# A change to a kernel

A Trainium2 kernel in Tile. Each change is traced through the code before it is run; then its result is given, and at the end why.

## The inputs

From the reference program:

~~~python
D_MODEL = 1024
BATCH = 1
SEQ = 256
DEPTH = 2
CHUNK = 64
Q_BLOCK = 128
D_MIX = D_MODEL
D_FF = 2816
CONV_K = 4
EPS = 1e-6
ROPE_THETA = 10000.0
GDN_HEADS = 4
GDN_DK = 64
GDN_DV = 64
GDN_QK_W = GDN_HEADS * GDN_DK
GDN_W = GDN_HEADS * GDN_DV
DIFF_HEADS = 4
DIFF_DH = 32
DIFF_DV = 2 * DIFF_DH
DIFF_QK_W = 2 * DIFF_HEADS * DIFF_DH
DIFF_W = DIFF_HEADS * DIFF_DV
SSD_HEADS = 4
SSD_P = 64
SSD_N = 128
SSD_G = 2
SSD_W = SSD_HEADS * SSD_P
MLSTM_HEADS = 4
MLSTM_DH = 64
MLSTM_W = MLSTM_HEADS * MLSTM_DH
IN_SPLITS = (GDN_QK_W, GDN_QK_W, GDN_W, GDN_W, GDN_HEADS, GDN_HEADS,
             DIFF_QK_W, DIFF_QK_W, DIFF_W,
             SSD_W, SSD_W + 2 * SSD_G * SSD_N, SSD_HEADS,
             MLSTM_W, MLSTM_W, MLSTM_W, MLSTM_W, MLSTM_HEADS, MLSTM_HEADS)
IN_COLS = sum(IN_SPLITS)
_first_inputs = first_inputs
_narrow_inputs = first_inputs
HEAD_DIM = 64
RET_HEADS = 4
RET_DK = 64
RET_DV = 128
DIL_HEADS = 4
SB_HEADS = 4
IN_WIDTH = sum(IN_SIZES)
BLOCK = 128
def setup_inputs(seed=0):
    out = dict(first_inputs(seed))
    for name, value in second_inputs(seed + 1).items():
        if name != "x":
            out[name + "_2"] = value
    return out
def setup_inputs(seed=0):
    import zlib
    import numpy as np
    out = dict(_drawn_inputs(seed))
    spreads = {}
    factors = {'b_ada_2': 2.992}
    for name, (base, spread) in spreads.items():
        noise = np.random.default_rng([zlib.crc32(name.encode()), seed]).standard_normal(out[name].shape)
        drawn = base * np.exp(spread * noise) if base else spread * noise
        out[name] = jnp.asarray(drawn.astype(out[name].dtype))
    for name, factor in factors.items():
        out[name] = (out[name] * factor).astype(out[name].dtype)
    return out
~~~

## The kernel

This version passes the check below. Parts that the changes do not touch are left out, as marked.

~~~python
import bisect
import itertools
import math
from contextlib import ExitStack
import numpy as np
import concourse.bass as bass
import concourse.tile as tile
from concourse import mybir
from concourse._compat import with_exitstack
F32 = mybir.dt.float32
F32R = mybir.dt.float32r
AF = mybir.ActivationFunctionType
# ... lines 13 to 16 left out
P = 128
D = 1024
S = 256
DFF = 2816
KD = D // P
KF = DFF // P
LAYERS = 2
EPS = 1e-6
LN_EPS = 1e-5
NEG = -1e30
ALPHA = (2.0 * LAYERS) ** 0.25
UNIT = 1024
NW = 6
NRAW = 4
# ... lines 31 to 44 stand in the diff
    le = i[:, None] <= i[None, :]
    c = {}
    c["u128"] = le
    c["ubd"] = le & same
    c["bd"] = same
    j = np.arange(64)
    c["ust"] = (i[:, None] % 64) <= j[None, :]
    c["eye64"] = (i[:, None] % 64) == j[None, :]
    c["mski"] = np.where((i[:, None] % 64) <= j[None, :], 0.0, NEG)
    lv = []
    for b in (1, 2, 4, 8, 16, 32):
        r, q = (i[:, None] % 64) // b, j[None, :] // b
        lv.append((r % 2 == 1) & (q == r - 1))
# ... lines 58 to 68 left out
def _block2_consts():
# ... lines 70 to 84 left out
    for h in range(4):
        lg = np.log1p(-np.exp2(-5.0 - h))
        dec.append(np.where(diff >= 0, np.exp(lg * np.maximum(diff, 0)), 0.0) * 0.125)
    c["rdec"] = np.concatenate(dec, 1)
    d = (P + i)[:, None] - tt[None, :]
    mult = (d <= 128).astype(int) + (d % 4 == 0) + (d % 16 == 0)
    with np.errstate(divide="ignore"):
        c["dmul"] = np.where((d >= 0) & (mult > 0), np.log(np.maximum(mult, 1)), NEG)
# ... lines 93 to 96 left out
def _pack(c):
    off, cols, n = {}, [], 0
    for k, v in c.items():
        v = np.asarray(v, np.float32)
        off[k] = (n, v.shape[1])
        cols.append(v)
# ... lines 103 to 108 left out
class Clock:
# ... lines 110 to 114 left out
    def region(ap):
        (ps, pn), free = ap.ap[0], ap.ap[1:]
        p, f = divmod(ap.offset, ps) if ps else (0, ap.offset)
        return p, p + pn, f, f + sum(s * (n - 1) for s, n in free) + 1
    def ready(self, ap, eng):
        a = self.region(ap)
        return max((t - LATENCY.get(eng, 0.12) * (e == eng) for b, t, e in self.wrote.get(ap.tensor.name, ())
                    if b[0] < a[1] and a[0] < b[1] and b[2] < a[3] and a[2] < b[3]), default=0.0)
    def tile(self, name, tag, bufs):
# ... lines 124 to 126 left out
        h.append(name)
    def place(self, eng, t, d):
# ... lines 129 to 132 left out
        for i, (s, e) in enumerate(iv):
# ... lines 134 to 140 left out
    def op(self, eng, d, outs, ins, after=0.0):
# ... lines 142 to 147 left out
        for a in outs:
            w = self.wrote.setdefault(a.tensor.name, [])
            r = self.region(a)
            w[:] = [x for x in w if not (r[0] <= x[0][0] and x[0][1] <= r[1] and r[2] <= x[0][2] and x[0][3] <= r[3])]
            w.append((r, end, eng))
# ... lines 153 to 176 left out
class View:
# ... lines 178 to 184 left out
    offset = property(lambda self: self.like.offset)
# ... lines 186 to 204 left out
class Pool:
    def __init__(self, prog, name, bufs=1, plan=None):
        self.prog, self.name, self.bufs, self.rings, self.plan, self.opened = prog, name, bufs, {}, plan, None
    def tile(self, shape, dt, tag, bufs):
        t = Tile(self.prog.psum if tag in Program.banks else self, f"{tag}#{next(self.prog.names)}", shape, dt, tag, bufs)
        t.pool.rings.setdefault(tag, []).append(t)
# ... lines 211 to 216 left out
        self.before, self.after, self.start, self.end, self.rank = {}, [], 0.0, 0.0, 0.0
class Program:
# ... lines 219 to 235 left out
    def add(self, eng, run, occ=0.0, done=0.0, size=0):
        op = Op(len(self.ops), eng, run, occ, done, size)
        self.ops.append(op)
        return op
    def after(self, op, first, lag=None):
# ... lines 241 to 244 left out
    def pool(self, name, bufs, ctx):
        p = Pool(self, name, bufs, PLANS.get(name))
        self.pools.append(p)
# ... lines 248 to 263 left out
    def rooms(self):
        for op in self.ops:
            for v in op.ins + op.outs:
                if not v.tile.ops or v.tile.ops[-1] is not op:
                    v.tile.ops.append(op)
        hosts, placed = {}, {c: [] for c in CELLS}
        for p in sorted(self.pools, key=lambda p: p.plan == "mix"):
            for tag, ring in p.rings.items():
                ring = sorted((t for t in ring if t.ops), key=lambda t: t.ops[0].i)
                if p.plan == "mix" or not ring:
                    continue
                n = max(t.bufs for t in ring)
                last = {b: [None] for b in range(n)}
                for t in ring:
                    self.slot(t, last)
                    if p.plan:
                        t.cell, t.at = p.plan[tag][t.slot]
                        placed[t.cell].append(t)
        for p in self.pools:
            if p.plan == "mix":
# ... lines 284 to 307 left out
    def pack(self, t, placed, recent):
        first, last, best = t.ops[0].i, t.ops[-1].i, None
        for c in ROOMS[t.dt]:
            near = [u for u in placed[c] if u.ops[0].i <= last and u.ops[-1].i >= first - 2000]
            for at in sorted({0, *(u.at + u.size for u in near)}):
                if at + t.size > CELLS[c]:
                    continue
                over = [u for u in near if u.at < at + t.size and at < u.at + u.size]
                if any(u.ops[-1].i >= first for u in over):
                    continue
# ... lines 318 to 320 left out
        if best is not None:
            _, t.cell, t.at = best
            placed[t.cell].append(t)
        return best is not None
    def slot(self, t, last):
        done = lambda b: last[b][0].ops[-1].i if last[b][0] is not None else -1
        t.slot = min(last, key=done)
        if done(t.slot) >= t.ops[0].i:
            raise ValueError(f"{t.name}: no room, {last[t.slot][0].name} is in use")
        t.gates = last[t.slot][0]
        last[t.slot][0] = t
    def link(self):
# ... lines 333 to 335 left out
                    self.touch(op, v, write)
        for p in self.pools:
            if p.opened is not None:
                for ring in p.rings.values():
                    for t in ring:
                        for op in t.ops:
                            self.after(op, p.opened, 0.0)
                            if op is not p.closed:
                                self.after(p.closed, op, 0.0)
    def touch(self, op, v, write):
        t = v.tile
        r = Clock.region(v)
        held = t
        if t.host is not None:
            held = t.host
            r = (r[0], r[1], r[2] + t.at, r[3] + t.at)
        if write and held.gates is not None:
            g = held.gates
            if g.gate is None:
                g.gate = self.add(None, None)
                for u in g.ops:
                    self.after(g.gate, u)
            self.after(op, g.gate, 0.0)
        keep = []
        for q, o, w in held.seen:
# ... lines 361 to 364 left out
            if not (write and hit and r[0] <= q[0] and q[1] <= r[1] and r[2] <= q[2] and q[3] <= r[3]):
                keep.append((q, o, w))
        keep.append((r, op, write))
# ... lines 368 to 377 left out
    def ranks(self, pe):
        for op in self.ops:
            op.after = []
        for op in self.ops:
            for o, lag in op.before.items():
                o.after.append((op, lag))
# ... lines 384 to 395 left out
    def topo(self, nxt):
# ... lines 397 to 400 left out
        while ready:
            op = ready.pop()
            out.append(op)
            for o, _ in op.after:
                n[o] -= 1
                if not n[o]:
                    ready.append(o)
            if op in nxt:
                o = nxt[op]
                n[o] -= 1
                if not n[o]:
                    ready.append(o)
        assert len(out) == len(self.ops), "a cycle"
        return out
    def place(self):
        free = {e: Timeline() for e in ("pe", "act", "dve", "pool", "sp", "actq", "wire")}
        for op in sorted(self.sorted, key=lambda o: -o.rank):
# ... lines 418 to 420 left out
            if op.eng is None:
                op.start, op.end = t, t
                continue
# ... lines 424 to 430 left out
    def emit(self):
# ... lines 432 to 436 left out
        for _ in range(ROUNDS):
            self.ranks(pe)
            end = self.place()
            self.says.append(round(end, 1))
# ... lines 441 to 444 left out
        with self.tc.manual_schedule(), \
                self.tc.tile_pool(name="psum", bufs=1, space=PSUM, reuse_waits="tile") as self.psum.live, \
                self.tc.tile_pool(name="cells", bufs=1, reuse_waits="tile") as self.cells.live:
            at = {op: i for i, op in enumerate(self.sorted)}
# ... lines 449 to 505 left out
PLANS = {
    "ffn": {"aA": row("A", 1), "aB": row("B", 1), "wLx": row("X", 2), "wHx": row("X", 2, at=2048),
            "rawx": row("R", 2) + row("S", 2), "sg": [("G", 1024), ("G", 0), ("G", 512)], "row": row("S", 2)},
    "mix1": "mix", "mix2": "mix",
    "sc2": {"h": row("G", 1)},
# ... lines 511 to 519 left out
class Engine:
# ... lines 521 to 544 left out
    def cost(self, name, outs, ins, a, k):
# ... lines 546 to 561 left out
        slow = ps or name in ("tensor_tensor", "scalar_tensor_tensor", "tensor_reduce", "transpose", "bn_stats")
# ... lines 563 to 567 left out
class Kern:
    def __init__(self, ctx, tc, a, out):
        self.ctx, self.tc, self.a, self.out = ctx, tc, a, out
        self.clock = Clock()
# ... lines 572 to 576 left out
        self.nraw, self.ada_gen, self.ada_rate, self.ada_due = 0, iter(()), 0.0, 0.0
# ... lines 578 to 580 left out
    def tl(self, pool, shape, tag, dt=F32, **k):
        t = pool.tile(list(shape), dt, tag, k.get("bufs") or pool.bufs)
        self.clock.tile(t.tensor.name, tag, k.get("bufs") or self.nbufs.get(tag, 1))
        return t
    def act(self, out, in_, func, **k):
        if func not in (AF.Exp, AF.Ln, AF.Silu):
            return self.nc.scalar.activation(out, in_, func, **k)
        grp = "silu" if func == AF.Silu else "exp"
        switch = self.last_table is not None and self.last_table[1] != grp
        if switch:
            name = "silu_and_others" if grp == "silu" else "natural_log_exp_and_others"
            self.prog.tables(lambda: self.tc.nc.scalar.preload_act_table_set(name))
        i = self.nc.scalar.activation(out, in_, func, after=self.table_end + (1.4 if switch else 0.0) - 0.12, **k)
        self.table_end = self.nc.scalar.last_end
        self.prog.table_user(i)
        self.last_table = (i, grp)
        return i
# ... lines 598 to 605 left out
    def mul(self, out, a, b, eng=None):
        return self.tt(out, a, b, ALU.mult, eng)
    def add(self, out, a, b, eng=None):
        return self.tt(out, a, b, ALU.add, eng)
    def sub(self, out, a, b, eng=None):
        return self.tt(out, a, b, ALU.subtract, eng)
    def stt(self, out, a, s, b, op0, op1, eng=None, **k):
        return (eng or self.nc.vector).scalar_tensor_tensor(out, a, s, b, op0, op1, **k)
# ... lines 614 to 632 left out
    def unit(self, src, a, n):
# ... lines 634 to 646 left out
        if self.local and ADA_FROM <= next(self.count) < ADA_TO:
            self.ada_due += self.ada_rate
# ... lines 649 to 656 left out
    def unit_cols(self, w, spans):
        n = sum(c for _, c in spans)
# ... lines 659 to 662 left out
        for c0, c in spans:
            self.nc.sync.dma_start(raw.rearrange("p (a n) -> p a n", a=KD)[:, :, o:o + c],
                                   w[:, c0:c0 + c].rearrange("(a p) n -> p a n", p=P))
# ... lines 666 to 670 left out
    def units(self, w, c0, n, kk, k0=0, k1=None):
        k1 = k1 or w.shape[0] // P
        return [(k, self.unit(w[k * P:(k + kk) * P, c0:c0 + n], kk, n)) for k in range(k0, k1, kk)]
    def rowb(self, src, pool=None):
        r = self.tl(pool or self.rows, [P, D], "row", bufs=2) if pool else self.tl(self.rows, [P, D], "row")
        self.nc.sync.dma_start(r, src.unsqueeze(0).to_broadcast([P, D]))
        return r
    def split_T(self, src, dst, nb, trp):
        for g in range(0, nb, 4):
            m = min(4, nb - g)
            p = self.tl(trp, [P, 512], "tr")
            for j in range(m):
                self.tr(p[:, j * P:(j + 1) * P], src[:, (g + j) * P:(g + j + 1) * P])
            pv = p[:, :m * P].rearrange("p (a n) -> p a n", a=m)
            H, L = dst[0][:, g:g + m], dst[1][:, g:g + m]
            self.nc.scalar.copy(H, pv)
            self.sub(L, pv, H.bitcast(F32))
    def tslice(self, hl, t):
        return hl[0][:, :, t * P:(t + 1) * P], hl[1][:, :, t * P:(t + 1) * P]
    def rs_1024(self, t, src2, eps, scale):
# ... lines 691 to 693 left out
        if src2.shape[1] == 2:
            s = self.tl(self.sm, [P, 1], "rs", bufs=4)
            self.add(s, src2[:, 0:1], src2[:, 1:2])
        self.ts(v, s, scale / D, scale * eps, ALU.mult, ALU.add)
        self.pow_rs(r, v)
        return r
    def pre_rms(self, t, row, trp):
        ss = self.tl(self.sm, [P, 2], "ss", bufs=4)
        h = self.tl(self.sc2 if t else self.sc, [P, D], "h")
        for n, c in enumerate(HALVES):
            self.nc.scalar.activation(h[:, c], self.x[t][:, c], AF.Square, accum_out=ss[:, n:n + 1])
        r = self.rs_1024(t, ss, EPS, 1.0)
        for n, c in enumerate(HALVES):
            self.stt(h[:, c], self.x[t][:, c], r, row[:, c], ALU.mult, ALU.mult)
            yield 0.5 if n else 7.5
            self.half_T(h, t, n, trp)
    def half_T(self, h, t, n, trp):
        hl = self.tslice(self.hT, t)
        self.split_T(h[:, HALVES[n]], (hl[0][:, 4 * n:4 * n + 4], hl[1][:, 4 * n:4 * n + 4]), 4, trp)
    def post_rms(self, t, acc, row, res):
        ss = self.tl(self.sm, [P, 2], "ss", bufs=4)
        yg = self.tl(self.sc2 if t else self.sc, [P, D], "h")
        for n, c in enumerate(HALVES):
            self.nc.scalar.activation(self.tl(self.sc, [P, 512], "junk", mybir.dt.bfloat16), acc[n], AF.Square,
                                      accum_out=ss[:, n:n + 1])
            self.mul(yg[:, c], acc[n], row[:, c])
        r = self.rs_1024(t, ss, EPS, 1.0 / (res * res))
        for c in HALVES:
            self.stt(self.x[t][:, c], yg[:, c], r, self.x[t][:, c], ALU.mult, ALU.add)
    def modulate(self, t, src, srow, brow, trp):
        h = self.tl(self.sc2 if t else self.sc, [P, D], "h")
        for n, c in enumerate(HALVES):
            self.mul(h[:, c], src[:, c], srow[:, c])
            self.add(h[:, c], h[:, c], brow[:, c])
            yield 0.9 if n else 9.0
# ... lines 729 to 760 stand in the diff
            big = self.pool("ffn", 1, ctx, reuse_waits="tile")
            pa = self.pool("pa", 4, ctx, space=PSUM, reuse_waits="tile")
            pb = self.pool("pb", 2, ctx, space=PSUM, reuse_waits="tile")
            trp = self.trp
            self.phase = big
            self.lp, nu = big, 2 * (DFF // 512 + 1) * KD // 2 + KF
            self.nrl, self.count, self.nraw = nrl, itertools.count(), -1
            self.nffn += 1
            na, nl = KA // 4, KA // 4 + NLOC
            self.local = iter(["a" if i >= nu - na else "x" if i >= nu - nl or (i % 3 == 2 and i < nu - nl - 8) else ""
                               for i in range(nu)])
            aA = self.tl(big, [P, 2, KA, S], "aA", F32R)
            aB = self.tl(big, [P, 2, KF - KA, S], "aB", F32R)
            for tag in ("wLx", "wHx", "rawx") if self.nffn % 2 else ("rawx", "wLx", "wHx"):
                self.tl(big, [P, UNIT], tag, F32 if tag == "rawx" else F32R, bufs=nrl if tag == "rawx" else NLOC)
# ... lines 776 to 782 stand in the diff
                tk = slice(t * P, (t + 1) * P)
                g, u = self.tl(pa, [P, 512], "pa"), self.tl(pa, [P, 512], "pa")
                sg = self.tl(big, [P, 512], "sg", bufs=3)
                for ps, uu in ((g, us[0]), (u, us[1])):
                    for k0, (H, L) in uu:
                        for kk in range(2):
                            k = k0 + kk
                            self.mm3(ps, (hH[:, k, tk], hL[:, k, tk]), (H[:, kk], L[:, kk]), k == 0, k == KD - 1)
# ... lines 791 to 797 stand in the diff
                nb = n // P
                sgs = []
                for m, w in enumerate((wg, wu)):
                    ps = [self.tl(pa, [P, 512], "pa") for _ in range(nb // 2)]
# ... lines 802 to 807 stand in the diff
                            self.act(sg, q, AF.Silu)
                            sgs.append(sg)
                        else:
                            sg, b = sgs[j], c0 // P + 2 * j
                            self.mul(sg, sg, q)
                            sv = sg.rearrange("p (a n) -> p a n", a=2)
                            H, L = act(b, 2)
                            nc.scalar.copy(H, sv)
                            self.sub(L, sv, H.bitcast(F32))
            acc = [[self.tl(pb, [P, 512], "pb") for _ in range(2)], [self.tl(pa, [P, 512], "pa") for _ in range(2)]]
# ... lines 818 to 822 left out
            self.down(wd, acc, act, lambda t: tail(t, acc[t], trp), STAG)
            self.local = None
    def down(self, w, acc, lT, tail, stagger):
        K = w.shape[0] // P
        def part(us, t):
            for c in range(2):
                cs = HALVES[c]
                for k, (H, L) in us:
                    l = [x[:, 0] for x in lT(k, 1, slice(t * P, (t + 1) * P))]
                    self.mm3(acc[t][c], l, (H[:, 0, cs], L[:, 0, cs]), k == 0, k == K - 1)
        us = []
        for k in range(K):
            us.append((k, self.unit(w[k * P:(k + 1) * P, :], 1, D)))
            if k < K - LAST:
                part(us[-1:], 0)
            if k < K - stagger:
                part(us[-1:], 1)
        part(us[-LAST:], 0)
        self.begin(tail(0), 0)
        for u in us[-stagger:-LAST]:
            part([u], 1)
        part(us[-LAST:], 1)
# ... lines 845 to 856 left out
    def ada_pieces(self):
        nc, last = self.nc, []
        for l in range(LAYERS):
            for m in range(9):
                acc = self.tl(self.adap, [P, D], "aacc")
                for k in range(KD):
                    rv = self.raw()
                    nc.sync.dma_start(rv, self.a["w_ada_2"][l, k * P:(k + 1) * P, m * D:(m + 1) * D])
                    cc = self.cond[:, k:k + 1]
                    if k == 0:
                        self.ts(acc, rv, cc, None, ALU.mult)
                    else:
                        self.stt(acc, rv, cc, acc, ALU.mult, ALU.add)
                    if k == 3 and last:
                        self.ada_row(*last.pop())
                    if k < KD - 1:
                        yield
                for n, c in enumerate(HALVES):
                    if last:
                        self.ada_row(*last.pop())
                    H, L = (self.tl(self.adap, [P, 512], q, F32R) for q in ("aaH", "aaL"))
                    nc.scalar.copy(H, acc[:, c])
                    self.sub(L, acc[:, c], H.bitcast(F32))
                    last.append((l, 2 * m + n, H, L))
                yield
        self.ada_row(*last.pop())
    def ada_row(self, l, j, H, L):
        nc, c0, m = self.nc, j * 512, j // 2
        row = self.tl(self.adap, [1, 512], "arow")
        nc.sync.dma_start(row, self.a["b_ada_2"][l:l + 1, c0:c0 + 512])
        ps = self.tl(self.trp, [P, 512], "tr")
# ... lines 888 to 892 left out
        elif m % 3 == 2:
            self.ts(row, row, 1.0, 1.0 if m == 5 else 0.5, ALU.add, ALU.mult)
        nc.sync.dma_start(self.mods[l, c0:c0 + 512].unsqueeze(0), row)
        self.mods_done = l * 18 + j + 1
    def mod_row(self, l, q, pool=None):
        while self.mods_done < l * 18 + 2 * q + 2:
            next(self.ada_gen, None)
        return self.rowb(self.mods[l, q * D:(q + 1) * D], pool)
    def ws3(self, ps, half, H, L, cols, k0):
        hH, hL = self.hT
        o = ps[:, half * S:(half + 1) * S]
        for kk in range(H.shape[1]):
            k = k0 + kk
            for i, (w, h) in enumerate(((H, hH), (H, hL), (L, hH))):
# ... lines 907 to 913 left out
    def softplus(self, out, x, pool, tag):
        e = self.tl(pool, list(x.shape), tag, bufs=1)
        self.nc.scalar.activation(e, x, AF.Abs)
        self.act(e, e, AF.Exp, scale=-1.0)
        self.act(e, e, AF.Ln, bias=1.0)
        self.stt(out, x, 0.0, e, ALU.max, ALU.add)
    def conv(self, u, c, col, blocks, nblk=6, tmp=None):
        G = self.nc.gpsimd
        for b in blocks:
            w = lambda j: self.cols[:, col + j * nblk + b:col + j * nblk + b + 1]
            self.ts(c[:, b], u[:, b, 0:S], w(0), None, ALU.mult, eng=G if tmp else None)
            for j in range(1, 4):
                if tmp:
                    x = tmp()
                    self.ts(x, u[:, b, j:j + S], w(j), None, ALU.mult, eng=G)
                    self.add(c[:, b], c[:, b], x, G)
                else:
                    self.stt(c[:, b], u[:, b, j:j + S], w(j), c[:, b], ALU.mult, ALU.add)
# ... lines 932 to 937 left out
    def head_norm(self, pool, o, n, w, gate, out, tag):
# ... lines 939 to 943 left out
        self.ts(ss, ss, 1.0 / w, EPS, ALU.mult, ALU.add)
# ... lines 945 to 952 left out
    def weave(self, fill, gens):
        ck = self.clock
        todo = [[*(g if isinstance(g, tuple) else (g, MARGIN)), 0.0] for g in gens]
        while todo or fill:
            when = [self.flags.get(c, math.inf) if isinstance(c, str) else c for _, _, c in todo]
            late = [t + (d[1] if fill else 0.0) for t, d in zip(when, todo)]
            i = next((i for i, t in enumerate(late) if t <= ck.pe), None)
            ck.end = 0.0
            if i is not None:
# ... lines 962 to 966 left out
                continue
# ... lines 968 to 973 left out
    def stream(self, jobs):
        us, nxt, held = {}, 0, 0
        for i, (n, _, steps) in enumerate(jobs):
            while nxt < len(jobs) and held + jobs[nxt][0] <= NW:
                held += jobs[nxt][0]
                us[nxt] = jobs[nxt][1]()
                nxt += 1
            for v in steps(us.pop(i)) if steps else ():
                yield v is None
            held -= n
    def mix(self, jobs, gens, wo, order, room, acc_of, users, rows, tail):
        us, oT, acc, left = {}, {}, {}, [list(order) for _ in range(2)]
        def unit(k):
            us[k] = self.unit(wo[k * P:(k + 1) * P, :], 1, D)
        def ahead(ks):
            return len(ks), lambda: [unit(k) for k in ks], None
        def fill():
            yield from self.stream(jobs + [ahead(order[i:i + 2]) for i in range(0, NW - 1, 2)])
            rows()
            while left[0] or left[1]:
                for k in order[len(us):]:
                    if any(order[len(us) - NW] in q for q in left):
                        break
                    unit(k)
                full = len(us) == KD
                ready = [(t, i, k) for i, k in enumerate(us) for t in range(2) if k in left[t]
                         and self.flags.get(f"o{k}{t}", math.inf) <= self.clock.pe
                         and (t or all(n in self.flags for n in users))]
                if not ready:
                    yield False
                    continue
                t, i, k = min(ready, key=lambda r: r if full else (r[1], r[0]))
                if t not in acc:
                    acc[t] = acc_of(t)
                ks, first = [k], len(left[t]) == KD
                if full and len(left[t]) <= LAST and sum(r[0] == t for r in ready) == len(left[t]):
                    ks = list(left[t])
                for c in range(2):
                    cs = HALVES[c]
                    for k in ks:
                        H, L = us[k]
                        o = oT[k & ~1][:, :, k & 1, t * P:(t + 1) * P]
                        self.mm3(acc[t][c], (o[:, 0], o[:, 1]), (H[:, 0, cs], L[:, 0, cs]),
# ... lines 1017 to 1019 left out
                if not left[t]:
                    self.flag(f"acc{t}done")
                yield True
        def outs():
            n = 0
            while n < KD:
                e = next((e for e in self.done if e[3] <= self.clock.pe), None)
                if e is None:
                    self.flags.pop("out", None)
                    yield (min(d[3] for d in self.done),) if self.done else "out"
                    continue
# ... lines 1031 to 1035 left out
                self.split_T(o, (ot[:, 0], ot[:, 1]), 2, self.trp)
# ... lines 1037 to 1040 left out
        def tails(t):
            yield f"acc{t}done"
            if t:
                yield "tail0"
                steps = tail(t, acc[t], self.trp)
                self.begin(steps, t)
                return
            yield from tail(t, acc[t], self.trp)
            self.flag("tail0")
        self.weave(fill(), [outs(), tails(0), tails(1)] + gens)
    def proj_jobs(self, w, J):
        hl = self.hT
        def ch(c0, n, evac):
            def steps(us):
                pss = [J() for _ in range(n // 256)]
                for k0, (H, L) in us:
                    for kk in range(0, H.shape[1], 2):
                        for i, ps in enumerate(pss):
# ... lines 1059 to 1062 left out
                for i, ps in enumerate(pss):
                    evac(i, ps.rearrange("p (a n) -> p a n", a=2))
            return n // 128, lambda: self.units(w, c0, n, 1024 // n), steps
        def tok(c0, n, evac, after=None):
            def steps(us, ts=(0, 1)):
                for t in ts:
                    tk = slice(t * P, (t + 1) * P)
                    ps = J()
                    for k0, (H, L) in us:
                        while after and after not in self.flags:
                            yield False
                        for kk in range(H.shape[1]):
                            k = k0 + kk
                            self.mm3(ps[:, :n], (hl[0][:, k, tk], hl[1][:, k, tk]), (H[:, kk], L[:, kk]),
# ... lines 1077 to 1080 left out
            return n // 128, lambda: self.units(w, c0, n, 1024 // n), steps
        return ch, tok
    def mixer1(self, l, rows, tail):
        nc = self.nc
        V, A, G = nc.vector, nc.scalar, nc.gpsimd
        w = self.a["w_in"][l]
        with ExitStack() as ctx:
# ... lines 1088 to 1091 left out
            trp = self.trp
# ... lines 1093 to 1112 left out
            def small(u):
# ... lines 1114 to 1121 left out
                V.tensor_copy(T["smT"], ps[0:20, 0:S])
                br = T["br"] = tl([4, S], "nsq", 2)
                self.act(br, T["smT"][0:4], AF.Exp, scale=-1.0)
                self.act(br, br, AF.Ln, bias=1.0)
                self.act(br, br, AF.Exp, scale=-1.0)
                self.flag("smT")
            def small_T():
                yield "smT"
                ps = self.tl(trp, [P, 512], "tr")
# ... lines 1131 to 1133 left out
                V.tensor_copy(T["sm"].rearrange("p t c -> p (t c)"), ps[:, 0:40])
# ... lines 1135 to 1141 left out
            def keep(name, tag, eng):
                def evac(t, ps):
                    T[name, t] = tl([P, 256], tag, 2)
                    (A.copy if eng is A else V.tensor_copy)(T[name, t], ps)
# ... lines 1146 to 1155 left out
            def mv(t, ps):
# ... lines 1157 to 1194 left out
    def gdn(self, l, m, GP, trp, T, r4, r8):
        nc = self.nc
        V, A, G = nc.vector, nc.scalar, nc.gpsimd
        sp = self.sp1[l]
        f2 = lambda ap: ap.rearrange("p t h -> p (t h)")
        tl = lambda shape, tag, bufs=1: self.tl(m, shape, tag, bufs=bufs)
        half = [slice(0, 64), slice(64, 128)]
        E = {}
        def main():
# ... lines 1204 to 1294 left out
            st = tl([P, 2, P], "gst")
# ... lines 1296 to 1352 left out
        def inverse(t):
# ... lines 1354 to 1362 left out
            for lv in range(6):
# ... lines 1364 to 1373 left out
                if lv < 5:
                    for q in half:
                        V.transpose(N[q, js], T_[q, js])
# ... lines 1377 to 1390 left out
    def diff(self, l, m, OP, trp, T, r4):
        nc = self.nc
        V, A, G = nc.vector, nc.scalar, nc.gpsimd
        sp = self.sp1[l]
        tl = lambda shape, tag, bufs=1: self.tl(m, shape, tag, bufs=bufs)
        sc = 32 ** -0.5
        qkT = tl([P, 4, S], "mqk")
        for t in range(2):
            yield f"rope{t}"
            ps = self.tl(trp, [P, 512], "tr")
# ... lines 1401 to 1403 left out
        for t in range(2):
            n = (t + 1) * P
            pT = tl([P, 4, 2, P], "oC")
            for j in range(2):
                e = tl([P, 4, S], "oA", 2)
                mx, rs = tl([P, 4], "dmx", 2), tl([P, 4], "drs", 2)
                for r in range(0, 4, 2):
# ... lines 1411 to 1416 left out
                    for i in range(2):
                        ps = pss[i][:, :n]
                        V.memset(ps[0:64, n - 64:n], NEG)
                        V.tensor_reduce(mx[:, r + i:r + i + 1], ps, AX.X, ALU.max)
                    self.ts(mx[:, r:r + 2], mx[:, r:r + 2], -sc, None, ALU.mult)
                    for i in range(2):
                        self.act(e[:, r + i, 0:n], pss[i][:, :n], AF.Exp, scale=sc, bias=mx[:, r + i:r + i + 1],
                                 accum_out=rs[:, r + i:r + i + 1])
                V.reciprocal(rs, rs)
                rv = rs.rearrange("p (h two) -> p h two", two=2)
                self.ts(rv[:, :, 1], rv[:, :, 1], self.lam[l], None, ALU.mult)
                for h in range(2):
                    e0, e1 = e[:, 2 * h, 0:n], e[:, 2 * h + 1, 0:n]
                    self.ts(e1, e1, rs[:, 2 * h + 1:2 * h + 2], None, ALU.mult)
                    self.stt(e0, e0, rs[:, 2 * h:2 * h + 1], e1, ALU.mult, ALU.subtract)
                yield 3.0
                ps = self.tl(trp, [P, 512], "tr")
# ... lines 1434 to 1451 left out
    def ssd(self, l, m, OP, trp, T, r4):
        nc = self.nc
        V, A, G = nc.vector, nc.scalar, nc.gpsimd
        sp = self.sp1[l]
        f2 = lambda ap: ap.rearrange("p t h -> p (t h)")
        tl = lambda shape, tag, bufs=1: self.tl(m, shape, tag, bufs=bufs)
# ... lines 1458 to 1474 left out
        for b in range(6):
            self.act(c[:, b], c[:, b], AF.Silu, bias=self.cols[:, 96 + l * 6 + b:97 + l * 6 + b])
# ... lines 1477 to 1504 left out
        ps = self.tl(trp, [P, 512], "tr")
# ... lines 1506 to 1513 left out
        for t in range(2):
# ... lines 1515 to 1525 left out
            pss.append(y)
        self.flag("ssd")
        for t, y in enumerate(pss):
# ... lines 1529 to 1532 left out
    def mlstm(self, l, m, OP, trp, T, r4):
        nc = self.nc
        V, A, G = nc.vector, nc.scalar, nc.gpsimd
        sp = self.sp1[l]
        f2 = lambda ap: ap.rearrange("p t h -> p (t h)")
        tl = lambda shape, tag, bufs=1: self.tl(m, shape, tag, bufs=bufs)
# ... lines 1539 to 1542 left out
        self.ts(y, y, -1.0, None, ALU.mult)
        self.softplus(lf, y, m, "me")
        self.ts(lf, lf, -1.0, None, ALU.mult)
# ... lines 1546 to 1557 left out
        for t in range(2):
# ... lines 1559 to 1562 left out
            V.tensor_reduce(mmx[:, t], w, AX.X, ALU.max)
# ... lines 1564 to 1590 left out
        self.act(en, en, AF.Exp, scale=-1.0)
# ... lines 1592 to 1594 left out
        qk, v1 = T["mqk"], [T["mv", t] for t in range(2)] if ("mv", 1) in T else None
# ... lines 1596 to 1612 left out
        v1 = [T["mv", t] for t in range(2)]
        hs = []
        for t in range(2):
# ... lines 1616 to 1628 left out
            V.reciprocal(dn, dn)
            h_ = tl([P, 256], "ho", 8)
            self.mul(r4(h_), pv[:, :, 0:64], self.bc(dn, 64))
            hs.append(h_)
        self.flag("mlstm")
        for t, h_ in enumerate(hs):
# ... lines 1635 to 1638 left out
    def setup(self):
        nc, a = self.nc, self.a
        V, A, G = nc.vector, nc.scalar, nc.gpsimd
# ... lines 1642 to 1644 left out
        self.sc = self.pool("sc")
        self.sc2 = self.pool("sc2")
        self.adap = self.pool("adap")
        self.x = [self.tl(self.const, [P, D], f"x{t}") for t in range(2)]
# ... lines 1649 to 1653 left out
        V.tensor_copy(self.onesr, self.c1("ones")[:, 0:1])
        self.sp1 = []
# ... lines 1656 to 1663 left out
        self.trp = self.pool("ptr", 2, space=PSUM, reuse_waits="tile")
        self.mods = self.prog.given(self.tc.dram_tile([LAYERS, 9 * D], F32, name="mods"), "mods", [LAYERS, 9 * D])
    def setup1(self):
        nc, a, V = self.nc, self.a, self.nc.vector
        self.con1 = self.tl(self.con1p, [P, C1_ARR.shape[1]], "con1")
        n = sum(n for _, n in SMALL) - 128
        par = self.tl(self.con1p, [P, 2, n], "par")
        lam = self.tl(self.phase, [P, 512], "sg", bufs=3)[:, :256].rearrange("p (l n) -> p l n", l=2)
# ... lines 1672 to 1679 left out
        self.sp1, self.lam = [], []
        for l in range(LAYERS):
# ... lines 1682 to 1686 left out
            self.sp1.append(d)
        lv = lam.rearrange("p l (i two n) -> p l i two n", i=2, two=2)
        self.mul(lv[:, :, :, 0], lv[:, :, :, 0], lv[:, :, :, 1])
        V.tensor_reduce(ls, lv[:, :, :, 0], AX.X, ALU.add)
        self.act(ls, ls, AF.Exp)
        self.sub(lm, ls[:, :, 0], ls[:, :, 1])
        for l, d in enumerate(self.sp1):
            li = 0.8 - 0.6 * math.exp(-0.3 * l)
            self.ts(lm[:, l:l + 1], lm[:, l:l + 1], li, None, ALU.add)
            self.lam.append(lm[:, l:l + 1])
            self.ts(d["diff_norm_g"], d["diff_norm_g"], 1.0 - li, None, ALU.mult)
            for k, n in (("gdn_a_log", "gdn_na"), ("ssd_a_log", "ssd_na")):
                self.act(d[k], d[k], AF.Exp)
                self.ts(d[k], d[k], -1.0, None, ALU.mult)
                d[n] = d[k]
    def block1(self):
        a = self.a
        with ExitStack() as ctx:
# ... lines 1705 to 1708 left out
            self.nc.sync.dma_start(self.x[1], a["x"][0, P:S, :])
            for t in range(2):
                self.begin(self.pre_rms(t, row, self.trp), t)
            steps = [(w, l) for l in range(LAYERS) for w in ("ffn1", "mix", "ffn2")]
            pres = [a[w + "_pre_g"][l] for w, l in steps[1:]] + [None]
            for (what, l), nxt in zip(steps, pres):
                r = {}
# ... lines 1716 to 1722 stand in the diff
                    else:
                        r["sc"], r["sh"] = (self.mod_row(0, q, self.phase) for q in (1, 0))
                def tail(t, acc, trp):
                    self.post_rms(t, acc, r["post"], 1.0 if what == "mix" else 0.5)
                    if nxt is not None:
# ... lines 1728 to 1734 stand in the diff
                    self.ffn(a[what + "_w_gate"][l], a[what + "_w_up"][l], a[what + "_w_down"][l], rows, tail,
                             NRL if nxt is not None else NRL - 2)
    def c2(self, k):
        o, n = C2_OFF[k]
        return self.con2[:, o:o + n]
    def block2(self):
        a = self.a
        with ExitStack() as ctx:
            cp = self.pool("con2p", 1, ctx)
# ... lines 1744 to 1750 stand in the diff
                def rows():
                    r["g"] = self.mod_row(l, 3 * j + 2)
                    r["gain"], r["bias"] = (self.rowb(a[n][l, j]) for n in ("ln_gain_2", "ln_bias_2"))
                    if nxt is not None:
                        r["scale"], r["shift"] = (self.mod_row(nxt[1], 3 * nxt[2] + q) for q in (1, 0))
                        b = self.tl(self.sc, [P, D], "h")
                        self.mul(b, r["bias"], r["scale"])
                        self.add(r["shift"], r["shift"], b)
                        self.mul(r["scale"], r["scale"], r["gain"])
                def tail(t, acc, trp):
                    yield from self.post_ln(t, acc, r, trp)
# ... lines 1762 to 1767 stand in the diff
        w = self.a["w_in_2"][l]
        r4 = lambda ap: ap.rearrange("p (h c) -> p h c", h=4)
        with ExitStack() as ctx:
            m = self.pool("mix2", 1, ctx, reuse_waits="tile")
            po = self.pool("po", 2, ctx, space=PSUM, reuse_waits="tile")
            pg = self.pool("pg", 2, ctx, space=PSUM, reuse_waits="tile")
            pj = self.pool("pj", 2, ctx, space=PSUM, reuse_waits="tile")
# ... lines 1775 to 1799 left out
            def stick_qk(i, ps):
                if i == 0:
                    T["sT"] = tl([P, 4, S], "sT")
                A.activation(T["sT"][:, 2 * i:2 * i + 2], ps, AF.Copy, scale=1.0 if i else 0.125)
                self.flag(f"sT{i}")
            qk, dv = tok(1536, 512, roped("o")), tok(2048, 256, keep("dv", 256))
            def attn(us):
                for t in range(2):
                    if t:
                        self.finish()
                    yield from qk[2](us[:4], (t,))
                    yield from dv[2](us[4:], (t,))
# ... lines 1812 to 1815 left out
            self.mix(jobs, gens, self.a["w_out_2"][l], (4, 5, 6, 7, 0, 1, 2, 3),
                     lambda k: self.tl(m, [P, 2, 2, S], room[k][0], F32R, bufs=room[k][1]),
                     lambda t: [J(), J()] if t else [GP(), GP()], ("stick",), rows, tail)
    def rope_T(self, T, q, name, t):
        ps = self.tl(self.trp, [P, 512], "tr")
# ... lines 1821 to 1836 left out
    def retention(self, m, OP, T, r4):
        V = self.nc.vector
        tl = lambda shape, tag, bufs=1: self.tl(m, shape, tag, bufs=bufs)
# ... lines 1840 to 1851 left out
        for t in range(2):
# ... lines 1853 to 1857 left out
            mv, st = tl([P, 4, 2], "rmv", 2), tl([P, 4, 6], "rst", 2)
            for h in range(4):
                V.bn_stats(st[:, h], ps[:, h * P:(h + 1) * P])
                V.bn_aggr(mv[:, h], st[:, h])
            rs = tl([P, 4], "rrs", 2)
            self.ts(rs, mv[:, :, 1], 1.0, 1e-6, ALU.mult, ALU.add)
            self.pow_rs(rs, rs)
            for h in range(4):
                hc = slice(h * P, (h + 1) * P)
                self.ts(o[:, hc], ps[:, hc], mv[:, h, 0:1], rs[:, h:h + 1], ALU.subtract, ALU.mult)
            hs.append(o)
        self.flag("ret")
        for t, o in enumerate(hs):
# ... lines 1871 to 1881 left out
    def dilated(self, m, OP, T, r4):
        V, A = self.nc.vector, self.nc.scalar
        tl = lambda shape, tag, bufs=1: self.tl(m, shape, tag, bufs=bufs)
        qk = tl([P, 4, S], "qkT", 2)
        for t in range(2):
# ... lines 1887 to 1891 left out
            mx, rs = tl([P, 4], "dmx", 2), tl([P, 4], "drs", 2)
            lm = self.c2("dmul")[:, S - n:S]
            for hb in range(2):
# ... lines 1895 to 1898 left out
                self.stt(self.par(e, hb)[:, :, 0:n], ps[:, :2 * n].rearrange("p (h s) -> p h s", h=2), 0.125,
                         self.bm(lm, 2), ALU.mult, ALU.add)
            V.tensor_reduce(mx, e[:, :, 0:n], AX.X, ALU.max)
            self.ts(mx, mx, -1.0, None, ALU.mult)
            for h in range(4):
                self.act(e[:, h, 0:n], e[:, h, 0:n], AF.Exp, bias=mx[:, h:h + 1], accum_out=rs[:, h:h + 1])
            V.reciprocal(rs, rs)
# ... lines 1906 to 1908 left out
            for h0 in range(0, 4, hn):
                ps = self.tl(self.trp, [P, 512], "tr")
# ... lines 1911 to 1922 left out
            self.mul(r4(o), r4(ps[:, :256]), self.bc(rs, 64))
            self.out_T(o, 4, t)
        self.flag("dil")
    def stick(self, m, GP, T, r4):
        V, A, G = self.nc.vector, self.nc.scalar, self.nc.gpsimd
        tl = lambda shape, tag, bufs=1: self.tl(m, shape, tag, bufs=bufs)
# ... lines 1929 to 1932 left out
        def each(s, hb, ps):
            e, z = self.par(sp[s], hb), self.par(zs[s], hb)
            A.activation(e, ps, AF.Abs)
            self.act(e, e, AF.Exp, scale=-1.0)
            self.act(e, e, AF.Ln, bias=1.0)
            self.stt(e, ps, 0.0, e, ALU.max, ALU.add)
# ... lines 1939 to 1958 left out
        for t in range(2):
# ... lines 1960 to 1963 left out
            V.tensor_copy(o, ps[:, :256])
# ... lines 1965 to 1991 left out
def kernel(**inputs):
# ... lines 1993 to 2004 left out
    out = nc.dram_tensor("out_0_dram", (1, S, D), F32, kind="ExternalOutput").ap()
# ... lines 2006 to 2009 left out
~~~

## The check

Each version is built for the chip and then run in the instruction-level simulator with its race detector on. The run must end, and the outputs must be finite and agree with the reference within bounds. A version can fail by a data race, a semaphore race, a deadlock, NaN or inf, wrong values, a read of memory that it has not written, or a refusal by the build. The simulator fills memory that was never written with NaN and refuses most reads of bytes that still belong to an earlier tile. Tile gives a tile its slot at its first write; tiles of one tag take their slots in the order in which the code first writes them, while other ready work may be reordered; a deadlock over slots is found when the kernel is built.

## Change 1, to the kernel above

~~~diff
--- before.py
+++ after.py
@@ -31,14 +31,15 @@
 NRL = 4
 NLOC = 2
 KA = 12
-STAG = 6
+STAG = 7
 LAST = 2
 AHEAD = 12.0
 MARGIN = 2.0
 MARGIN_G = 1.0
 HALVES = [slice(0, 512), slice(512, 1024)]
-ADA_RATE = 0.58
 ADA_FROM, ADA_TO = 12, 74
+ADA1 = 16
+ADA2 = [24, 26, 30, 0]
 def _block1_consts():
     i = np.arange(P)
     same = (i[:, None] // 64) == (i[None, :] // 64)
@@ -729,32 +730,29 @@
             self.half_T(h, t, n, trp)
     def post_ln(self, t, acc, r, trp):
         V, x = self.nc.vector, self.x[t]
-        z = self.tl(self.sc2 if t else self.sc, [P, D], "h")
+        h = self.tl(self.sc2 if t else self.sc, [P, D], "h")
         st = self.tl(self.sm, [P, 12], "bn", bufs=2)
         for n, c in enumerate(HALVES):
-            self.mul(z[:, c], acc[n], r["g"][:, c])
-            self.stt(z[:, c], x[:, c], ALPHA, z[:, c], ALU.mult, ALU.add)
-            V.bn_stats(st[:, n * 6:n * 6 + 6], z[:, c])
+            self.mul(h[:, c], acc[n], r["g"][:, c])
+            self.stt(x[:, c], x[:, c], ALPHA, h[:, c], ALU.mult, ALU.add)
+            V.bn_stats(st[:, n * 6:n * 6 + 6], x[:, c])
         mv = self.tl(self.sm, [P, 2], "mv", bufs=2)
         V.bn_aggr(mv, st)
         v = self.tl(self.sm, [P, 1], "rv", bufs=4)
         rs = self.tl(self.sm, [P, 1], "rr", bufs=4)
         self.ts(v, mv[:, 1:2], 1.0, LN_EPS, ALU.mult, ALU.add)
         self.pow_rs(rs, v)
-        last = "scale" not in r
-        a, b = (r["gain"], r["bias"]) if last else (r["scale"], r["shift"])
+        if "scale" in r:
+            for n, c in enumerate(HALVES):
+                self.stt(h[:, c], x[:, c], mv[:, 0:1], r["scale"][:, c], ALU.subtract, ALU.mult)
+                self.stt(h[:, c], h[:, c], rs, r["shift"][:, c], ALU.mult, ALU.add)
+                yield 0.9 if n else 9.0
+                self.half_T(h, t, n, trp)
         for n, c in enumerate(HALVES):
-            self.stt(x[:, c], z[:, c], mv[:, 0:1], r["gain"][:, c], ALU.subtract, ALU.mult)
-            if last:
-                self.stt(x[:, c], x[:, c], rs, b[:, c], ALU.mult, ALU.add)
+            self.stt(x[:, c], x[:, c], mv[:, 0:1], r["gain"][:, c], ALU.subtract, ALU.mult)
+            self.stt(x[:, c], x[:, c], rs, r["bias"][:, c], ALU.mult, ALU.add)
+            if "scale" not in r:
                 self.nc.sync.dma_start(self.out[0, t * P:(t + 1) * P, c], x[:, c])
-                continue
-            self.stt(z[:, c], z[:, c], mv[:, 0:1], a[:, c], ALU.subtract, ALU.mult)
-            self.stt(z[:, c], z[:, c], rs, b[:, c], ALU.mult, ALU.add)
-            yield 0.9 if n else 9.0
-            self.half_T(z, t, n, trp)
-        if not last:
-            self.stt(x, x, rs, r["bias"], ALU.mult, ALU.add)
     def ffn(self, wg, wu, wd, rows, tail, nrl=NRL):
         nc = self.nc
         with ExitStack() as ctx:
@@ -776,7 +774,7 @@
             def act(k, n=1, tk=slice(0, S)):
                 return [(aA[:, i, k:k + n, tk] if k < KA else aB[:, i, k - KA:k - KA + n, tk]) for i in range(2)]
             hH, hL = self.hT
-            us = [self.units(w, 0, 512, 2) for w in (wg, wu)]
+            us, firsts = [self.units(w, 0, 512, 2) for w in (wg, wu)], []
             for t in range(2):
                 if t:
                     self.finish()
@@ -791,7 +789,8 @@
                     if ps is g:
                         self.act(sg, g, AF.Silu)
                 self.mul(sg, sg, u)
-                self.split_T(sg, act(0, 4, tk), 4, trp)
+                firsts.append((sg, act(0, 4, tk)))
+            self.split_T(*firsts[0], 4, trp)
             rows()
             for c0 in range(512, DFF, 512):
                 n = min(512, DFF - c0)
@@ -802,6 +801,8 @@
                     for k0, (H, L) in self.units(w, c0, n, 2):
                         for b in range(nb):
                             self.ws3(ps[b // 2], b % 2, H, L, slice(b * P, (b + 1) * P), k0)
+                    if c0 == 512 and m == 0:
+                        self.split_T(*firsts[1], 4, trp)
                     for j, q in enumerate(ps):
                         if m == 0:
                             sg = self.tl(big, [P, 512], "sg", bufs=3)
@@ -1716,7 +1717,7 @@
                 def rows():
                     if not self.sp1:
                         self.setup1()
-                        self.ada_rate = ADA_RATE
+                        self.ada_rate = ADA1 / (ADA_TO - ADA_FROM)
                     r["post"] = self.rowb(a[what + "_post_g"][l])
                     if nxt is not None:
                         r["pre"] = self.rowb(nxt)
@@ -1728,7 +1729,7 @@
                         yield from self.pre_rms(t, r["pre"], trp)
                     else:
                         yield from self.modulate(t, self.x[t], r["sc"], r["sh"], trp)
-                self.ada_rate = ADA_RATE if what != "mix" and self.sp1 else 0.0
+                self.ada_rate = ADA1 / (ADA_TO - ADA_FROM) if what != "mix" and self.sp1 else 0.0
                 if what == "mix":
                     self.mixer1(l, rows, tail)
                 else:
@@ -1744,7 +1745,6 @@
             self.rows = self.pool("rows2", 5, ctx)
             self.con2 = self.tl(cp, [P, C2_ARR.shape[1]], "con2")
             self.nc.scalar.dma_start(self.con2, a["con2"])
-            self.ada_rate = ADA_RATE
             steps = [(w, l, j) for l in range(LAYERS) for j, w in enumerate(("ffn1", "mix", "ffn2"))]
             for (what, l, j), nxt in zip(steps, steps[1:] + [None]):
                 r = {}
@@ -1762,6 +1762,7 @@
                 if what == "mix":
                     self.mixer2(l, rows, tail)
                 else:
+                    self.ada_rate = ADA2[2 * l + j // 2] / (ADA_TO - ADA_FROM)
                     self.ffn(a[what + "_w_gate_2"][l], a[what + "_w_up_2"][l], a[what + "_w_down_2"][l], rows, tail, NRL - 2)
     def mixer2(self, l, rows, tail):
         V, A = self.nc.vector, self.nc.scalar
~~~

### Trace

1. The hunks, in order.
- Constants: `STAG` 6 to 7, used by `down`; `ADA_RATE` removed; `ADA1 = 16` and `ADA2 = [24, 26, 30, 0]` added.
- `post_ln`: the pre-norm sum is kept in `x` instead of `z`; tag "h" in `sc`/`sc2` is scratch; the final normalisation of `x` moves after the `half_T` calls.
- `ffn`, three hunks: a list `firsts`; both first `split_T` calls are deferred, one to just after the `t` loop, one into `c0 == 512, m == 0`. Touches tag "sg" (bufs=3, cell G), "tr" in PSUM, `aA`.
- `block1`, two hunks: `ada_rate` becomes 16/62.
- `block2`, two hunks: `ada_rate` set per ffn from `ADA2`.

2. `STAG = 7`. K = 2816/128 = 22. `part(us[-1:], 1)` runs for k < 15, so units 0..14; `us[-7:-2]` gives 15..19, `us[-2:]` gives 20, 21. Each k occurs once for t = 1, with `k == 0` first and `k == K - 1` last. For t = 0: k < 20, then 20, 21. The sums are complete.

3. Are seven weight units able to be alive at once? Units 15..21 stay live until the t = 1 tail. `na = KA // 4 = 3`, `nl = 3 + NLOC = 5`: the last three units are "a", the two before are "x", and units 15, 16 are "" (i is not below `nu - nl - 8`), from a ring that NW = 6 suggests is six deep. Two ordinary, two "x" with `bufs=NLOC` = 2, three "a". The earlier "x" units lie below `nu - 13`, k < 9, and are dead by then. The "a" units appear to reuse `aA`, read for k < 12, which t = 1 has finished since 12 < 15. The body of `unit` is left out; the printed counts fit.

4. `post_ln` values. `h = acc*g`, then `x = ALPHA*x + h`, in place over the same access pattern; `bn_stats` reads `x[:, c]`, the same value as the old `z`. With "scale": `h = (x - mean)*scale`, then `h*rs + shift`, as before. Then `x = (x - mean)*gain`, `x*rs + bias`, which equals the old two-step result. The function still contains `yield`, so `yield from` works; for the last step the body runs without yielding and both halves are stored after their second `stt`. All operands are SBUF tensors with pointer scalars from partition 0; `mul` has one PSUM input, `acc[n]`.

5. Lifetimes across the yields. `mv` (bufs=2) and `r["gain"]` are now read after the yields. `mv` has one tile per t, two in all; the next `post_ln` comes a whole step later. `r["gain"]` sits in `rows2` with 5 slots holding g, gain, bias, scale, shift. `r["bias"]` was already read at the very end, and the next `rows()` begins with `r["g"]`, then gain, then bias. For t = 1 the rest of the tail is run by `self.finish()`, in the `t` loop when the next step is an `ffn` and in `attn` when it is `mixer2`, before `rows()`; gain's last read is one instruction before bias's last read, so `slot` finds it free whenever bias was. In `block2`, `r = {}` rebinds per step, but `post_ln` holds `r` as an argument. This closes.

6. Tag "sg", allocation order for one ffn. S0 (t = 0): written by Silu, multiplied, read by `split_T(*firsts[0])` after the loop. S1 (t = 1): written in the loop, last read by `split_T(*firsts[1])`. Then `rows()`, then the `c0` loop. At `c0 = 512`, n = 512, nb = 4, `ps` has 2 tiles. For m = 0 the new `split_T` is recorded before `for j, q in enumerate(ps)`, so S1 is finished before S2 and S3 are first written. `slot` picks the slot with the earliest last use and raises only if `done(t.slot) >= t.ops[0].i`. S0 takes slot 0, S1 slot 1, S2 the unused slot 2, S3 slot 0. No raise in an ordinary ffn.

7. The first ffn has one more "sg" tile: `rows()` calls `setup1`, with `lam = self.tl(self.phase, [P, 512], "sg", bufs=3)`. At that moment S0 is dead, S1 is live in slot 1, and lam takes slot 2. Its last printed use is `tensor_reduce(ls, lv...)` inside `setup1`. S2 then takes slot 0, S3 the earlier of slot 2 and slot 1, that is slot 2; both are finished. Three slots suffice.

8. Does cell G overlap? "sg" is planned at `("G", 1024), ("G", 0), ("G", 512)`, and `"sc2": {"h": row("G", 1)}` puts the t = 1 "h" tile in G too, width 1024, so by the printed offsets columns 0..1023. S1 in slot 1 occupies G 0..511 and now lives past `rows()`. Who writes sc2 "h" in that interval? The t = 1 tail of the previous step is completed by `self.finish()` before S1's first write, the Silu. The `rows()` of `block2` allocates `b` from `self.sc`, not `sc2`. The next sc2 tile is made in `tail(1)` of `down`, long after `c0 = 512`. `touch` orders accesses by region on the host. S0, whose life now spans `self.finish()` and the reads of sc2 "h", sits at G 1024, outside 0..1023. No live data is overwritten.

9. The slice `tk` in `firsts` is bound at `act(0, 4, tk)`, so each entry names its own token half of `aA[:, i, 0:4]`. The first readers are the matmuls of `down`, after both writes. `trp` "tr" tiles are allocated and consumed within one `split_T`, between whole `ws3` groups that accumulate in "pa" banks; separate tiles, so no `first_mm` zero region is shared.

10. Ada pacing. `ADA_RATE` is removed and all three printed uses are replaced. The index `2*l + j//2` gives 0, 1, 2, 3 for (0,0), (0,2), (1,0), (1,2): in range. Total pieces are 2 × 9 × 8 = 144 yields. Block 1 paces at most 4 × 16 = 64, block 2 gives 80, together 144; before, 4 × 36 = 144 were paced in block 1. Is a `mods` row read before it is written? `mod_row` loops `while self.mods_done < l * 18 + 2 * q + 2: next(self.ada_gen, None)`, so any shortfall is made up before `rowb` is recorded. For l = 1, q = 8 the target is 36, reached by the final `ada_row`, so the loop ends.

11. More ada work now runs in block 2, whose ffns have `NRL - 2` "rawx" slots, and catch-up may run inside `rows()` of `mixer2`, needing (0, q ≤ 7): about 65 pieces against roughly 64 + 24 done; for l = 1, q = 7 needs about 140 against 144 less rounding. Each `rv` is loaded and consumed at once, and `adap` is opened in `setup`. `self.raw` is left out. The last ffn's `mod_row(1, 8)` forces the final rows inside an ffn.

12. Weighing. No fault follows from the printed lines. The riskiest new access is the late read of S1 in cell G, closed by `split_T(*firsts[1], 4, trp)` standing before the next "sg" allocations and by `b` coming from `self.sc`. The remaining doubt lies in the unseen `unit` and room checks under `STAG = 7`. The forecast is a pass.

Verdict before the run: it passes the check (chance of passing: 80 in 100).

### Result

The version produced NaN or inf.

~~~text
NonfiniteError: mods_57 has 65536 nan elements, 50%
~~~

## Trying a fix

The message counts 65536 NaN elements as 50%, so the access has 131072, which fits the 128 × 1024 broadcast that `rowb` reads from `mods`; one 512-column half, one `ada_row` write, was unwritten. `mod_row` only guarantees recorded order, and `place` schedules by rank and dependencies. Those come from `Clock.region`: the read has partition step 0 and keeps its flat offset in the free range, while the unsqueezed one-row write goes through `divmod` if its step is nonzero. Then the ranges miss each other, likely the case here. Pacing 144 pieces inside block 1 left time; `ADA1` and `ADA2` put writes just before their reads. The repair must tie each row read to its two writes. Explicit edges do so without guessing the view's step. No other printed DRAM scratch is read back.

~~~diff
--- before.py
+++ after.py
@@ -895,9 +895,13 @@
             self.ts(row, row, 1.0, 1.0 if m == 5 else 0.5, ALU.add, ALU.mult)
         nc.sync.dma_start(self.mods[l, c0:c0 + 512].unsqueeze(0), row)
+        self.mod_writes.append(self.prog.ops[-1])
         self.mods_done = l * 18 + j + 1
     def mod_row(self, l, q, pool=None):
         while self.mods_done < l * 18 + 2 * q + 2:
             next(self.ada_gen, None)
-        return self.rowb(self.mods[l, q * D:(q + 1) * D], pool)
+        r = self.rowb(self.mods[l, q * D:(q + 1) * D], pool)
+        for w in self.mod_writes[l * 18 + 2 * q:l * 18 + 2 * q + 2]:
+            self.prog.after(self.prog.ops[-1], w)
+        return r
     def ws3(self, ps, half, H, L, cols, k0):
         hH, hL = self.hT
@@ -1665,4 +1669,5 @@
         self.trp = self.pool("ptr", 2, space=PSUM, reuse_waits="tile")
         self.mods = self.prog.given(self.tc.dram_tile([LAYERS, 9 * D], F32, name="mods"), "mods", [LAYERS, 9 * D])
+        self.mod_writes = []
     def setup1(self):
         nc, a, V = self.nc, self.a, self.nc.vector
~~~

Writes are appended in the order l * 18 + j, so the slice holds exactly the two halves of the row, and both precede the read in recorded order; the new edges cannot close a cycle there. The patch assumes that one `dma_start` adds one op at the end of `prog.ops` and that `after` keeps the default completion lag. The hidden bodies and a later fault from `STAG` remain the risks. Chance of passing: 72 in 100.

The patched version passed the check.

The run bears out that the missing order between store and load was the fault: the added edges cure it and keep the whole pacing change. They add only the two stores that each load needs. "Pacing 144 pieces inside block 1" is false: about 135 were paced there. That the regions miss, and that one `dma_start` ends `prog.ops`, rest on left-out lines. `Clock.region` is unmended, so another access to `mods` could miss again; the patched version was not run on a chip.

## Why change 1 failed

`place` sorts by `rank`, so the recorded order of these DMAs holds only through an edge. In the passing kernel 4 × 58 × 0.58, about 135 of 144 pieces, were recorded in block 1, well before the block 2 loads of the later rows. A chip would likely read stale DRAM (not run).

The trace in hindsight. Step 10 said "any shortfall is made up before `rowb` is recorded". It took recorded order for executed order. The printed `manual_schedule()`, `place` sorting by `-o.rank`, and `touch` calling `Clock.region` show that order needs an edge. Applying `divmod(ap.offset, ps) if ps else (0, ap.offset)` to the store and to the broadcast load would have raised the doubt, even without the step of `unsqueeze(0)`.

The counts are also off. `nu` is 48 + 22 = 70, so the window 12..74 covers 58 units, not 62. Block 1 paces about 60, not 64; block 2 about 75, not 80; the old block 1 about 135, not 144.

Step 11's "about 65 pieces against roughly 64 + 24" should read 68 against about 82. It skipped layer 0's `ffn2`, where `mod_row(1, 1)` needs 92 and catch-up is forced even at 88. Its last store is then recorded directly before the load. Step 12's "No fault follows from the printed lines" falls with step 10: the riskiest access was the `mods` load, not the late read of S1 in cell G. The patched version passed with `STAG = 7` and the deferred `split_T` calls kept, so the doubt that step 12 left over `unit` and the room checks did not come true.

To carry over. When a change moves a DRAM store close to the load that reads it, in a kernel that reorders ops with its own dependency tracker, compute the tracker's region for both access patterns and confirm that they overlap, or add the edge explicitly. A loop that forces recorded order does not create the edge.
